# Finer start of the kernel: the first input tile and the vector table each loaded in two parts

A Trainium2 kernel in raw Bass, reviewed for correctness before it was run.

## The reference

~~~python
import math
import jax, jax.numpy as jnp
from jax import lax
import numpy as np
D_MODEL = 1024
BATCH = 1
SEQ = 512
DEPTH = 2
DEC_BATCH = 1
DEC_SEQ = 512
PAST_LEN = 128
N_MIXERS = 2
N_A_LAYERS = (DEPTH + 1) // 2
N_B_LAYERS = DEPTH // 2
HEAD_DIM = 64
DILATION_PAIRS = ((128, 1), (512, 4), (2048, 16))
N_GROUPS_A = len(DILATION_PAIRS)
HEADS_PER_GROUP = 4
N_HEADS_A = N_GROUPS_A * HEADS_PER_GROUP
ATTN_WIDTH = N_HEADS_A * HEAD_DIM
CHUNK = 128
GATE_WIDTH = D_MODEL
N_SPATIAL_GROUPS = 8
SPATIAL_GROUP_WIDTH = GATE_WIDTH // N_SPATIAL_GROUPS
D_FF = 2816
CONV_WIDTH = 3
EPS = 1e-6
NEG_INF = -1e30
kernel_name = 'hybrid_dilated_attn_chunk_gmlp_encoder'
def rmsnorm(x, g):
    xf = x.astype(jnp.float32)
    y = xf * lax.rsqrt(jnp.mean(xf * xf, axis=-1, keepdims=True) + EPS)
    return (y * g.astype(jnp.float32)).astype(x.dtype)
def alibi_slopes(n):
    return jnp.exp2(-8.0 * jnp.arange(1, n + 1, dtype=jnp.float32) / n)
def _dilated_group(q, k, v, r, half, slopes):
    B, S, H, Dh = q.shape
    L = S // r
    blk = half
    nblk = -(-L // blk)
    Lp = nblk * blk
    pad = Lp - L
    def by_residue(t):
        return t.reshape(B, L, r, H, Dh).transpose(0, 2, 1, 3, 4)
    qr, kr, vr = by_residue(q), by_residue(k), by_residue(v)
    qb = jnp.pad(qr, ((0, 0), (0, 0), (0, pad), (0, 0), (0, 0))).reshape(B, r, nblk, blk, H, Dh)
    def windows(t):
        tp = jnp.pad(t, ((0, 0), (0, 0), (blk, pad + blk), (0, 0), (0, 0)))
        parts = [tp[:, :, o * blk:o * blk + Lp].reshape(B, r, nblk, blk, H, Dh) for o in range(3)]
        return jnp.concatenate(parts, axis=3)
    kw, vw = windows(kr), windows(vr)
    s = jnp.einsum('brnihd,brnmhd->brnhim', qb, kw, preferred_element_type=jnp.float32) * (Dh ** -0.5)
    qi = jnp.arange(blk)[:, None]
    km = jnp.arange(3 * blk)[None, :]
    rel = km - blk - qi
    key_pos = jnp.arange(nblk)[:, None] * blk - blk + jnp.arange(3 * blk)[None, :]
    valid = (jnp.abs(rel) <= half)[None] & ((key_pos >= 0) & (key_pos < L))[:, None, :]
    dist = (r * jnp.abs(rel)).astype(jnp.float32)
    s = s - slopes.astype(jnp.float32)[:, None, None] * dist
    s = jnp.where(valid[:, None], s, NEG_INF)
    lse = jax.nn.logsumexp(s, axis=-1)
    p = jnp.exp(s - lse[..., None]).astype(v.dtype)
    o = jnp.einsum('brnhim,brnmhd->brnihd', p, vw)
    o = o.reshape(B, r, Lp, H, Dh)[:, :, :L].transpose(0, 2, 1, 3, 4).reshape(B, S, H, Dh)
    lse = lse.transpose(0, 1, 2, 4, 3).reshape(B, r, Lp, H)[:, :, :L].transpose(0, 2, 1, 3).reshape(B, S, H)
    return o, lse
def dilated_attention_mixer(h, w_qkv, g_q, g_k, w_o):
    B, S, _ = h.shape
    qkv = h @ w_qkv
    q, k, v = jnp.split(qkv, 3, axis=-1)
    q = rmsnorm(q.reshape(B, S, N_HEADS_A, HEAD_DIM), g_q)
    k = rmsnorm(k.reshape(B, S, N_HEADS_A, HEAD_DIM), g_k)
    v = v.reshape(B, S, N_HEADS_A, HEAD_DIM)
    slopes = alibi_slopes(N_HEADS_A)
    outs, lses = [], []
    for g, (w, r) in enumerate(DILATION_PAIRS):
        sl = slice(g * HEADS_PER_GROUP, (g + 1) * HEADS_PER_GROUP)
        o, l = _dilated_group(q[:, :, sl], k[:, :, sl], v[:, :, sl], r, w // (2 * r), slopes[sl])
        outs.append(o)
        lses.append(l)
    alpha = jax.nn.softmax(jnp.stack(lses, axis=0), axis=0)
    o = jnp.concatenate([outs[g] * alpha[g][..., None].astype(outs[g].dtype) for g in range(N_GROUPS_A)], axis=2)
    return o.reshape(B, S, ATTN_WIDTH) @ w_o
def chunk_gmlp_mixer(h, w_in, g_v, w_s, b_s, w_out):
    B, S, _ = h.shape
    z = jax.nn.gelu(h @ w_in)
    u, v = jnp.split(z, 2, axis=-1)
    v = rmsnorm(v, g_v)
    vc = v.reshape(B, S // CHUNK, CHUNK, N_SPATIAL_GROUPS, SPATIAL_GROUP_WIDTH)
    s = jnp.einsum('gpq,bnqgc->bnpgc', w_s, vc) + b_s.T[:, :, None]
    return (u * s.reshape(B, S, GATE_WIDTH)) @ w_out
def conv_gated_ffn(h, w_up, conv_w, conv_b, w_down):
    a = h @ w_up
    C = a.shape[-1]
    a = lax.conv_general_dilated(a, conv_w[:, None, :].astype(a.dtype), window_strides=(1,),
                                 padding=((CONV_WIDTH // 2, CONV_WIDTH // 2),),
                                 dimension_numbers=('NWC', 'WIO', 'NWC'),
                                 feature_group_count=C) + conv_b
    gate, val = jnp.split(a, 2, axis=-1)
    return (jax.nn.silu(gate) * val) @ w_down
def trunk(x, attn_norm_g, attn_w_qkv, attn_q_norm_g, attn_k_norm_g, attn_w_o,
          gmlp_norm_g, gmlp_w_in, gmlp_v_norm_g, gmlp_w_spatial, gmlp_b_spatial, gmlp_w_out,
          ffn_norm_g, ffn_w_up, ffn_conv_w, ffn_conv_b, ffn_w_down):
    for i in range(DEPTH):
        j = i // N_MIXERS
        if i % N_MIXERS == 0:
            x = x + dilated_attention_mixer(rmsnorm(x, attn_norm_g[j]), attn_w_qkv[j],
                                            attn_q_norm_g[j], attn_k_norm_g[j], attn_w_o[j])
        else:
            x = x + chunk_gmlp_mixer(rmsnorm(x, gmlp_norm_g[j]), gmlp_w_in[j], gmlp_v_norm_g[j],
                                     gmlp_w_spatial[j], gmlp_b_spatial[j], gmlp_w_out[j])
        x = x + conv_gated_ffn(rmsnorm(x, ffn_norm_g[i]), ffn_w_up[i], ffn_conv_w[i], ffn_conv_b[i], ffn_w_down[i])
    return x
def setup_inputs(seed: int = 0) -> dict:
    key = jax.random.key(seed)
    ks = jax.random.split(key, 18)
    f32 = jnp.float32
    def nrm(k, shape, scale):
        return jax.random.normal(k, shape, f32) * scale
    def gain(k, shape):
        return 1.0 + 0.02 * jax.random.normal(k, shape, f32)
    return {
        'x_prompt': nrm(ks[0], (BATCH, SEQ, D_MODEL), 1.0),
        'x_sample': nrm(ks[1], (DEC_BATCH, DEC_SEQ, D_MODEL), 1.0),
        'attn_norm_g': gain(ks[2], (N_A_LAYERS, D_MODEL)),
        'attn_w_qkv': nrm(ks[3], (N_A_LAYERS, D_MODEL, 3 * ATTN_WIDTH), D_MODEL ** -0.5),
        'attn_q_norm_g': gain(ks[4], (N_A_LAYERS, HEAD_DIM)),
        'attn_k_norm_g': gain(ks[5], (N_A_LAYERS, HEAD_DIM)),
        'attn_w_o': nrm(ks[6], (N_A_LAYERS, ATTN_WIDTH, D_MODEL), ATTN_WIDTH ** -0.5),
        'gmlp_norm_g': gain(ks[7], (N_B_LAYERS, D_MODEL)),
        'gmlp_w_in': nrm(ks[8], (N_B_LAYERS, D_MODEL, 2 * GATE_WIDTH), D_MODEL ** -0.5),
        'gmlp_v_norm_g': gain(ks[9], (N_B_LAYERS, GATE_WIDTH)),
        'gmlp_w_spatial': nrm(ks[10], (N_B_LAYERS, N_SPATIAL_GROUPS, CHUNK, CHUNK), CHUNK ** -0.5),
        'gmlp_b_spatial': gain(ks[11], (N_B_LAYERS, N_SPATIAL_GROUPS, CHUNK)),
        'gmlp_w_out': nrm(ks[12], (N_B_LAYERS, GATE_WIDTH, D_MODEL), GATE_WIDTH ** -0.5),
        'ffn_norm_g': gain(ks[13], (DEPTH, D_MODEL)),
        'ffn_w_up': nrm(ks[14], (DEPTH, D_MODEL, 2 * D_FF), D_MODEL ** -0.5),
        'ffn_conv_w': nrm(ks[15], (DEPTH, CONV_WIDTH, 2 * D_FF), CONV_WIDTH ** -0.5),
        'ffn_conv_b': nrm(ks[16], (DEPTH, 2 * D_FF), 0.02),
        'ffn_w_down': nrm(ks[17], (DEPTH, D_FF, D_MODEL), D_FF ** -0.5),
    }
def reference(x_prompt, x_sample, attn_norm_g, attn_w_qkv, attn_q_norm_g, attn_k_norm_g, attn_w_o,
              gmlp_norm_g, gmlp_w_in, gmlp_v_norm_g, gmlp_w_spatial, gmlp_b_spatial, gmlp_w_out,
              ffn_norm_g, ffn_w_up, ffn_conv_w, ffn_conv_b, ffn_w_down):
    y_prompt = trunk(x_prompt, attn_norm_g, attn_w_qkv, attn_q_norm_g, attn_k_norm_g, attn_w_o,
                     gmlp_norm_g, gmlp_w_in, gmlp_v_norm_g, gmlp_w_spatial, gmlp_b_spatial, gmlp_w_out,
                     ffn_norm_g, ffn_w_up, ffn_conv_w, ffn_conv_b, ffn_w_down)
    y_sample = trunk(x_sample, attn_norm_g, attn_w_qkv, attn_q_norm_g, attn_k_norm_g, attn_w_o,
                     gmlp_norm_g, gmlp_w_in, gmlp_v_norm_g, gmlp_w_spatial, gmlp_b_spatial, gmlp_w_out,
                     ffn_norm_g, ffn_w_up, ffn_conv_w, ffn_conv_b, ffn_w_down)
    return (y_prompt, y_sample)
_drawn_inputs = setup_inputs
def setup_inputs(seed=0):
    import zlib
    import numpy as np
    out = dict(_drawn_inputs(seed))
    spreads = {}
    factors = {'attn_norm_g': 8.0,
     'attn_q_norm_g': 8.0,
     'attn_k_norm_g': 8.0,
     'gmlp_norm_g': 3.43,
     'gmlp_v_norm_g': 24.827,
     'gmlp_b_spatial': 24.855,
     'ffn_conv_b': 11.968,
     'ffn_norm_g': 8.0}
    for name, (base, spread) in spreads.items():
        noise = np.random.default_rng([zlib.crc32(name.encode()), seed]).standard_normal(out[name].shape)
        drawn = base * np.exp(spread * noise) if base else spread * noise
        out[name] = __import__('jax').numpy.asarray(drawn.astype(out[name].dtype))
    for name, factor in factors.items():
        out[name] = (out[name] * factor).astype(out[name].dtype)
    return out
~~~

## The kernel before

This version passed the check below.

Parts that the change does not touch are left out, as marked.

~~~python
from contextlib import ExitStack
import concourse.bass as bass
from concourse import mybir
F32 = mybir.dt.float32
F32R = mybir.dt.float32r
ACT = mybir.ActivationFunctionType
ALU = mybir.AluOpType
AX_X = mybir.AxisListType.X
ds = bass.ds
P = 128
D = 1024
S = 512
KD = D // P
NS = 2
HD = 64
AW = 768
KO = AW // P
R = 4
FF = 2816
FT = FF // P
NLAYER = 2
EPS = 1e-6
QK_TILES = 2 * KO
VH = AW // 2
GH = D // 2
NT = S // P
SLOPES = [2.0 ** (-8.0 * (h + 1) / 12) for h in range(12)]
KEYS = S + 2 * P
NUNIT = NS * 4 * R
UP_QK = 0
UP_U = UP_QK + QK_TILES * NS
DN_QKN = 0
DN_WO = DN_QKN + QK_TILES * NS
DN_ST2 = DN_WO + KD * NS
DN_WOUT = DN_ST2 + 4
WT_QK = 0
WT_WO = WT_QK + QK_TILES
WT_U = WT_WO + KD
WT_WOUT = WT_U + KD
P1, P2, P6, P5, P7, P3, P4 = range(7)
A11, A12, A21, A22, S1, S2, S4, S3 = range(8)
WEIGHT = (A11, A12, S2, S1, S3, S4, A22)
OPENS = (True, True, False, True, False, False, False)
NOP = 7
NUP = FT
PLAIN = 3
NWIN = NUP - PLAIN
HALFK = 4
ORDER = tuple((j, q) for j in range(NUP) for q in range(4 if j < PLAIN else NOP))
POS = {jq: n for n, jq in enumerate(ORDER)}
NENT = len(ORDER)
RING = 4
READY = {P1: 4, P5: 5, P2: 9, P6: 10, P3: 11, P7: 12, P4: 13}
NB = 13
NADD = 4 * PLAIN + 3 * NWIN
NSWEEP = 2
NTILE = NSWEEP * FT
GROUPS = tuple((4 * w + m, s) for w in range(NSWEEP) for s in range(NS) for m in range(4))
# ... lines 59 to 61 left out
BANKS = 4
def build(nc, xT, w_qkv, w_o, w_in, w_out, w_up, w_down, wsT, bs, vec, dist, squares, yT):
    with ExitStack() as ctx:
        def sem(name):
            return ctx.enter_context(nc.semaphore(name))
# ... lines 67 to 77 left out
        NV = vec.shape[1]
        v_sb, at = place("vectors", [P, NV], F32, at)
        eps, at = place("eps", [P, 2], F32, at)
        rstd_col, at = place("rstd_col", [P, NS, NT], F32, at)
# ... lines 82 to 90 left out
        act1_at = at
        act1h, at = place("act1h", [P, KD, NS, S], F32R, at)
        act1l, at = place("act1l", [P, KD, NS, S], F32R, at)
        act2_at = at
        act2h, at = place("act2h", [P, KD, NS, S], F32R, at)
        act2l, at = place("act2l", [P, KD, NS, S], F32R, at)
        r_at = at
        KB = 1024
        actP = (act1h, act1l)
        actQ = (act2h, act2l)
        qk, at = place("qk", [P, QK_TILES, NS, S], F32, act2_at)
# ... lines 102 to 127 left out
        for layer, u_at, d_at in ((0, act2_at, act1_at), (1, act1_at, act2_at)):
# ... lines 129 to 131 left out
            spl_at = (0, 4, 8, 12) if layer == 0 else (16, 20, 0, 4)
            spl = [place(f"spl{n}{q}", [P, 2, HALFK, P], F32R, r_at + a * KB)[0] for q, a in enumerate(spl_at)]
            sums, _ = place("sums" + n, [P, 4, HALFK, P], F32, r_at + (16 if layer == 0 else 8) * KB)
            b_at = {P1: d_at, P2: d_at + 16 * KB, P5: d_at + 32 * KB, P6: u_at, P7: u_at + 16 * KB,
# ... lines 136 to 151 left out
        t1, u2 = rstd[:, 0], rstd[:, 1]
        hidden = nc.dram_tensor("hidden_kept", (NLAYER, FT, P, NS, S), F32).ap()
        x_kept = nc.dram_tensor("x_kept", (NLAYER, KD, P, NS * S), F32).ap()
        u_sb, at = place("u", [P, KD, NS, S], F32, act1_at)
        gv_sb, at = place("gv_tokens", [P, NS, NT, D], F32, at)
        gw, at = place("gw", [P, 4, 2, GH], F32R, r_at)
        gwh, gwl = gw[:, :, 0], gw[:, :, 1]
        u_first_ld = [place(f"u_first_ld{q}", [P, KD, P], F32, act1_at + (2 + 3 * q) * NS * S * 4)[0]
                      for q in range(2)]
        u_first = [place(f"u_first{q}", [P, 2, KD, P], F32R, act1_at + (3 + 3 * q) * NS * S * 4)[0]
                   for q in range(2)]
        squares2 = ffn_mem[0]["yg"]
        mwh, at = place("mwh", [P, 2, KD, P], F32R, r_at)
        mwl, at = place("mwl", [P, 2, KD, P], F32R, at)
        ws_sb, at = place("ws_sb", [P, KD, P], F32, r_at + 18 * KB)
        bs_sb, at = place("bs_sb", [P, KD, P], F32, at)
        gws, _ = place("gws", [P, 4, GH], F32, at)
        mws, at = place("mws", [P, 2, KD, P], F32, at)
        assert at <= nc.sbuf_usable_end
        bank = ctx.enter_context(nc.psum_tensor("bank", [P, 8, S], F32))
        bank_flat = bank[:].rearrange("p b n -> p (b n)")
        G_ATTN, G_GMLP, G_FFN, G_V, G_QK = 0, 8, 16, 32, 40
        CW, CB = 52, 52 + NLAYER * 3 * 2 * FT
        def col(c):
            return v_sb[:, ds(c, 1)]
        const_ld = sem("const_ld")
        mat_ld = sem("mat_ld")
        dist_ld = sem("dist_ld")
        gml_ld = sem("gml_ld")
        x_ld = [sem(f"x_ld{k}") for k in range(KD)]
        x_first_ld = sem("x_first_ld")
        x_first_hi = sem("x_first_hi")
        x_first_lo = sem("x_first_lo")
        eps_set = sem("eps_set")
        up_mm = sem("up_mm")
        up_ev = sem("up_ev")
        dn_mm = sem("dn_mm")
        dn_ev = sem("dn_ev")
        qk_ld = [sem(f"qk_ld{q}") for q in range(2)]
        wt_ld = [sem(f"wt_ld{q}") for q in range(2)]
        wt_hi = sem("wt_hi")
        wt_split = sem("wt_split")
        vs_ld = [sem(f"vs_ld{q}") for q in range(4)]
        vs_hi = sem("vs_hi")
        vs_split = sem("vs_split")
        vs_used = sem("vs_used")
        v_mm = sem("v_mm")
        v_ev = sem("v_ev")
        raw_ld = [sem(f"raw_ld{q}") for q in range(2)]
        w_sum = sem("w_sum")
        sp_hi = sem("sp_hi")
        sp_lo = sem("sp_lo")
        prod = sem("prod")
# ... lines 205 to 285 left out
            return z_sb[:, n % 3] if n % 3 < 2 else z2_sb
        def banks(j):
            z = j % 2
            return 5 * z, 5 * z + 1, 5 * z + 2, 3 + z
        def raw_landed(layer, j):
            return 32 * (layer * NUP // 2 + j // 2 + 1)
        NPASS = 4
        NSLAB = NPASS * KD
        NSLAB_V = 2 * KD
        V_ORDER = ((0, 0), (1, 1), (2, 2), (3, 3), (4, None), (5, 4), (6, None), (7, 5), (None, 6), (None, 7))
        @block.sync
        def _(sp):
            w_qk = w_qkv.rearrange("(k p) n -> p k n", p=P)
            w_o_v = w_o.rearrange("(k p) n -> p k n", p=P)
            w_in_v = w_in.rearrange("(k p) n -> p k n", p=P)
            w_out_v = w_out.rearrange("(k p) n -> p k n", p=P)
            def slabs(stage, w, c0, width, n0, halves, others):
                for sl in range(len(halves) * KD):
                    half, k = halves[sl // KD], sl % KD
                    if sl >= 4:
                        sp.wait_ge(vs_split, n0 + sl - 3)
                    sp.dma_start(stage[:, sl % 4], w[:, k, c0 + half * width:c0 + (half + 1) * width]) \
                        .then_inc(vs_ld[sl % 4], 16)
                    others(sl)
            def with_v_slab(sl):
                if sl == 0:
                    sp.dma_start(x[:, 0, 0], xT[0, :, 0]).then_inc(x_first_ld, 16)
                    sp.dma_start(x[:, 0, 1], xT[0, :, 1]).then_inc(x_ld[0], 16)
                for k in {1: (1,), 2: (2,), 3: (3, 4, 5, 6, 7)}.get(sl, ()):
                    sp.dma_start(x[:, k], xT[k]).then_inc(x_ld[k], 16)
                if sl == 3:
                    for i, m in enumerate((ident, heads1, ones)):
                        sp.dma_start(m[:], squares[i]).then_inc(mat_ld, 16)
                if sl == 8:
                    qk_load(0)
                    qk_load(1)
            def qk_load(t):
                for h in range(2):
                    to = (h if t % 3 == 0 else 1 - h) * HD
                    c = t * P + h * HD
                    sp.dma_start(qws[:, t % 2, :, to:to + HD], w_qk[:, :, c:c + HD]).then_inc(qk_ld[t % 2], 16)
            slabs(vws, w_qk, 2 * AW, VH, 0, (0, 1), with_v_slab)
            for t in range(2, QK_TILES):
                sp.wait_ge(wt_split, t - 1)
                qk_load(t)
            sp.wait_ge(wt_split, QK_TILES)
            sp.dma_start(dist_sb[:], dist).then_inc(dist_ld, 16)
            sp.wait_ge(up_mm, UP_U)
            for q in range(2):
                sp.dma_start(ows[:, q], w_o_v[:, :, q * P:(q + 1) * P]).then_inc(wt_ld[q], 16)
            with sp.Fori(0, KD // 2 - 1) as j:
                for q in range(2):
                    sp.wait_ge(wt_split, j * 2 + (WT_WO + q + 1))
# ... lines 339 to 418 left out
            ffn_loads(1)
            for i, (m, s) in enumerate(GROUPS):
                sp.wait_ge(x_add, len(GROUPS) + i + 1)
                sp.dma_start(yT[m, :, s], x[:, m, s]).then_inc(stored, 16)
            sp.wait_ge(stored, 16 * KD * NS)
        @block.tensor
        def _(pe):
# ... lines 426 to 444 left out
                        last = mm(bank[:, 4 + n % 4, c:c + 1], sumsq[:, s, c * P:(c + 1) * P], ones[:, 0:1],
                                  start=True, stop=True)
                    last.then_inc(dn_mm, 1)
            def qk_group(n0, m0, r):
                q, s = r // 2, r % 2
                if s == 0:
                    pe.wait_ge(wt_split, m0 + (q + 1))
                up_group(n0 + r, r, qwh[:, q], qwl[:, q], actP, s)
            def qk_norm(n0, r):
                pe.wait_ge(qn_sq, n0 + (r + 1))
                pe.wait_ge(dn_ev, n0 + (DN_QKN + r + 1))
                b = bank[:, 4 + (DN_QKN + r) % 4]
                mm(b, heads1_r[:], sq_high[:], start=True, stop=False)
                mm(b, heads1_r[:], sq_low[:], start=False, stop=True).then_inc(dn_mm, 1)
            def v_tokens():
                for h in range(2):
                    for k in range(KD):
                        sl = KD * h + k
                        pe.wait_ge(vs_split, sl + 1)
                        for b in range(NS * NT):
                            s, c = b // NT, b % NT
                            if h == 0 and c == 0:
                                if k == 0 and s == 0:
                                    pe.wait_ge(x_first_lo, 1)
                                else:
                                    pe.wait_ge(xg_lo, k + 1)
                            if h and k == 0:
                                pe.wait_ge(v_ev, b + 1)
                                pe.wait_ge(v_row, b + 1)
                            if h == 0 and k == KD - 2 and b == NS * NT - 1:
                                pe.wait_ge(v_root, 1)
                            o = bank[:, b, 0:VH]
                            xh, xl = act1h[:, k, s, c * P:(c + 1) * P], act1l[:, k, s, c * P:(c + 1) * P]
                            mm(o, xh, vwh[:, sl % 4], start=(k == 0), stop=False, skip_group_check=True)
                            mm(o, xh, vwl[:, sl % 4], start=False, stop=False, skip_group_check=True)
                            last = mm(o, xl, vwh[:, sl % 4], start=False, stop=(k == KD - 1),
                                      skip_group_check=True)
                            if k == KD - 1:
                                if h == 0:
                                    pe.wait_ge(v_dg, s + 1)
                                    last = mm(bank[:, b, VH:S], ones[:], v_diag[:, s, c], start=True, stop=True,
                                              skip_group_check=True)
                                last.then_inc(v_mm, 1)
                        if k < KD - 1:
                            last.then_inc(vs_used, 1)
                        if h == 0 and k == KD - 3:
                            pe.wait_ge(mat_ld, 16 * 3)
                            pe.wait_ge(sq_add, KD)
                            for b in range(NS * NT):
                                s, c = b // NT, b % NT
                                last = mm(bank[:, NS * NT - 1, VH + b:VH + b + 1], sumsq[:, s, c * P:(c + 1) * P],
                                          ones[:, 0:1], start=False, stop=True, skip_group_check=True)
                            last.then_inc(v_stat, 1)
# ... lines 498 to 547 left out
            def scores(n):
# ... lines 549 to 554 left out
                if n >= 1:
                    pe.wait_ge(z_seg, 3 * n)
                mine = slice(rho * P, (rho + 1) * P)
                for g in range(3):
                    rows = slice(HD, P) if (j % 2) ^ (g > 0) else slice(0, HD)
                    qs = qk[rows, g + KO * (j // 2), s, mine]
                    k_tile = KO // 2 + g + KO * (j // 2)
# ... lines 562 to 577 left out
            def values(n):
# ... lines 579 to 585 left out
                pt = pT[:, n % 2]
                mine = slice(rho * P, (rho + 1) * P)
                b0, b1 = 4 + 2 * pair, 5 + 2 * pair
                rows = slice(HD * (j % 2), HD * (j % 2) + HD)
                def near(c):
                    return mm(bank[0:HD, b0, mine], vt[:, s, c, j * HD:(j + 1) * HD], pt[:, c * P:(c + 1) * P],
# ... lines 592 to 779 left out
        def slab_wait(eng, sl, n0):
            if sl < 4:
                return
            p, k = (sl - 4) // KD, (sl - 4) % KD
            if n0:
                used, mms, per = 2 * (KD - 1), NS * 2 * NT, NT
            else:
                used, mms, per = 0, 0, NS * NT
            if k == KD - 1:
                eng.wait_ge(v_mm, mms + (p + 1) * per)
            else:
                eng.wait_ge(vs_used, used + p * (KD - 1) + k + 1)
        @block.scalar
        def _(act):
            A = nc.scalar.activation
            def value(v):
                return v if isinstance(v, int) else act.snap(act.to_reg(v))
            def ring_hi(tile, stage, wh, used=None, q=None):
                q = tile % 2 if q is None else q
                if tile < QK_TILES:
                    act.wait_ge(qk_ld[q], (tile // 2) * 32 + 32)
                else:
                    act.wait_ge(wt_ld[q], ((tile - QK_TILES) // 2) * 16 + 16)
                if used is not None:
                    act.wait_ge(used[0], used[1])
                A(wh[:, q], stage[:, q], ACT.Copy).then_inc(wt_hi, 1)
            act.dma_start(v_sb[:], vec).then_inc(const_ld, 16)
            act.wait_ge(eps_set, 1)
            A(rstd_col[:, 0, 0:1], eps[:, 0:1], ACT.Copy).then_inc(table_ld, 1)
            act.wait_ge(const_ld, 16)
            def slab_hi(sl, stage, wh, n0):
                act.wait_ge(vs_ld[sl % 4], 16 * ((n0 + sl) // 4 + 1))
                slab_wait(act, sl, n0)
                A(wh[:, sl % 4], stage[:, sl % 4], ACT.Copy).then_inc(vs_hi, 1)
            def x_hi(k):
                if k == 0:
                    act.wait_ge(x_first_ld, 16)
                    A(act1h[:, 0, 0], x[:, 0, 0], ACT.Copy, scale=col(G_ATTN)).then_inc(x_first_hi, 1)
                    act.wait_ge(x_ld[0], 16)
                    A(act1h[:, 0, 1], x[:, 0, 1], ACT.Copy, scale=col(G_ATTN)).then_inc(xg_hi, 1)
                else:
                    act.wait_ge(x_ld[k], 16)
                    A(act1h[:, k], x[:, k], ACT.Copy, scale=col(G_ATTN + k)).then_inc(xg_hi, 1)
            for k, sl in V_ORDER:
                if sl is not None:
                    slab_hi(sl, vws, vwh, 0)
                if k is not None:
                    x_hi(k)
                    if k >= 4:
                        act.wait_ge(sq_add, k - 3)
                    A(xsq[:, k % 4], x[:, k], ACT.Square).then_inc(sq_done, 1)
            act.wait_ge(v_stat, 1)
            act.wait_ge(table_ld, 1)
            A(rstd_col[:].rearrange("p s c -> p (s c)"), bank[:, NS * NT - 1, VH:VH + NS * NT], ACT.Sqrt,
              scale=1.0 / D, bias=eps[:, 0:1]).then_inc(v_root, 1)
            def root(n, width):
                act.wait_ge(dn_mm, n + 1)
                b = bank[:, 4 + n % 4, 0:width]
                A(b, b, ACT.Sqrt, scale=1.0 / D, bias=eps[:, 0:1]).then_inc(st_sqrt, 1)
            def v_out(h, b):
                s, c = b // NT, b % NT
                if b == 0 and h == 0:
                    act.wait_ge(v_rec, 1)
                act.wait_ge(v_mm, NS * NT * h + b + 1)
                A(vt[:, s, c, h * VH:(h + 1) * VH], bank[:, b, 0:VH], ACT.Copy, scale=rstd_col[:, s, c:c + 1]) \
                    .then_inc(v_ev, 1)
                if h == 0:
                    A(rstd[:, s, c * P:(c + 1) * P], bank[:, b, VH:S], ACT.Copy).then_inc(v_row, 1)
            def token_ev(p, dst, width, func):
                half, s = p // 2, p % 2
                for c in range(NT):
                    act.wait_ge(v_mm, NS * 2 * NT + p * NT + c + 1)
                    A(dst[:, s, c, half * width:(half + 1) * width], bank[:, 4 * s + c, 0:width], func,
                      scale=rstd_col[:, s, c:c + 1]).then_inc(v_ev, 1)
            for sl in range(KD, NSLAB_V):
                if sl == KD + 4:
# ... lines 856 to 875 left out
            def qk_sqrt(n, r):
                act.wait_ge(dn_mm, n + (DN_QKN + 1))
                b = bank[:, 4 + (DN_QKN + r) % 4]
                A(b, b, ACT.Sqrt, scale=1.0 / HD, bias=eps[:, 0:1]).then_inc(qn_sqrt, 1)
            act.wait_ge(mat_ld, 16 * 3)
            A(heads1_r[:], heads1[:], ACT.Copy).then_inc(heads_set, 1)
# ... lines 882 to 888 left out
            def normed(n):
                act.wait_ge(z_rec, n + 1)
                z = z_buf(n)
                A(z, z, ACT.Copy, scale=smax[:, n % 3, 3:4]).then_inc(z_done, 1)
            for n in range(NUNIT + 3):
                u = n - 2
# ... lines 895 to 901 left out
                if n < NUNIT:
                    act.wait_ge(z_nmax, n + 1)
                    z = z_buf(n)
                    A(z, z, ACT.Exp, scale=HD ** -0.5, bias=smax[:, n % 3, 1:2],
                      accum_out=smax[:, n % 3, 2:3]).then_inc(z_exp, 1)
                if n in (0, 1, 2):
# ... lines 908 to 918 left out
                if u >= 0 and u % R == R - 1:
                    s, j = u // (4 * R), (u // R) % 4
                    pair = (u // R) % 2
                    rows = slice(HD * (j % 2), HD * (j % 2) + HD)
                    act.wait_ge(pv_mm, u + 1)
                    A(act1h[:, j, s], bank[:, 4 + 2 * pair], ACT.Copy).then_inc(o_hi, 1)
                    A(act1h[rows, 4 + j // 2, s], bank[rows, 5 + 2 * pair], ACT.Copy).then_inc(o_hi, 1)
            def wo_body(j, split):
                for q in range(2):
# ... lines 928 to 935 left out
            def resid_x(n, m, s, dst, gain, xg_n, sq_n, perm):
                added = value(n + (BANKS + 1))
                act.wait_ge(const_ld, 16)
                act.wait_ge(dn_ev, added)
                A(xv(m, s, True), xsum[:, perm].rearrange("p (r i) -> p r i", r=R), ACT.Copy).then_inc(x_nat, 1)
                back = value(xg_n + (1 - 8))
                act.wait_ge(const_ld, 16)
                act.wait_ge(x_nat, back)
                resid_n(m, s, dst, gain, sq_n)
# ... lines 945 to 947 left out
            def resid_hi(m, s, dst, gain):
                A(dst[0][:, ds(m, 1), s].rearrange("p o n -> p (o n)"), xv(m, s), ACT.Copy,
                  scale=col(m + gain)).then_inc(xg_hi, 1)
            def resid_sq(m, s, sq_n, square=sq[:]):
                before = value(sq_n)
                act.wait_ge(const_ld, 16)
                act.wait_ge(sq_add, before)
                A(square, xv(m, s), ACT.Square).then_inc(sq_done, 1)
# ... lines 956 to 960 left out
            def ffn(layer):
# ... lines 962 to 993 left out
                def mid(j, q):
                    tile = j + (FT if q % 2 else 0)
                    tap = CW + layer * 3 * 2 * FT + 2 * FT + tile
                    a, b, c, d = banks(j)
                    if j < PLAIN:
# ... lines 999 to 1005 left out
                    dst = (yg[:, 0], hb[:, 1], yg[:, 1], hb[:, 0])[q]
                    A(dst, bank[:, (b, d, c, a)[q]], ACT.Identity, scale=col(tap),
                      bias=col(CB + layer * 2 * FT + tile)).then_inc(cv_mid, 1)
                def gate(j, s):
                    act.wait_ge(cv_done, (u0 + j) * 4 + 2 * s + 1)
# ... lines 1011 to 1016 left out
                def first_jobs():
# ... lines 1018 to 1020 left out
                    act.wait_ge(st_col, layer + 1)
                    A(rstd_col[:].rearrange("p s c -> p (s c)"), bank[:, 6, 0:NS * NT], ACT.Sqrt, scale=1.0 / D,
                      bias=eps[:, 0:1]).then_inc(st_root, 1)
                    act.wait_ge(x_out, 16 * KD * (layer + 1))
                    act.wait_ge(xg_lo, KD + 32 * layer + 16)
                    for k in range(HALFK):
                        A(x[:, k, 1], x[:, k, 1], ACT.Copy, scale=col(G_FFN + layer * KD + k)).then_inc(b_gain, 1)
                    hi(5)
                    for s in range(NS):
# ... lines 1030 to 1116 left out
                    mid(NUP - 1, 3)
                    gate(NUP - 1, 1)
                    for n in range(3, NTILE):
                        tile_hi(n)
                        if layer == 0 and FT + 3 <= n < FT + 11:
                            next_hi(n - FT - 3)
                            next_square(n - FT - 3)
                    if layer == 0:
                        for i in range(4):
                            slab_hi(i, gws, gwh, NSLAB_V)
                        for i in range(8, 12):
                            next_hi(i)
                            next_square(i)
                        for i in range(12, 16):
                            next_square(i)
                        for i in range(12, 16):
                            next_hi(i)
                return before, first_jobs, up_job, down
            def rest_of_ffn(first_jobs, up_job, down):
                first_jobs()
                for j in range(PLAIN, NUP):
                    up_job(j)
                down()
            before, first_jobs, up_job, down = ffn(0)
            before()
            wo_body(KD // 2 - 1, False)
            rest_of_ffn(first_jobs, up_job, down)
            def v_norm(s):
                for c in range(NT):
                    for half in range(2):
                        n = s * 2 * NT + 2 * c + half
                        if n:
                            act.wait_ge(vv_ss, n)
                        A(sq[:], gv_sb[:, s, c, half * GH:(half + 1) * GH], ACT.Square,
                          accum_out=vss[:, s, c, half:half + 1]).then_inc(vv_ss, 1)
                act.wait_ge(vv_sum, s + 1)
                A(vrs[:, s], vrs[:, s], ACT.Sqrt, scale=1.0 / D, bias=eps[:, 0:1]).then_inc(vv_sqrt, 1)
            for sl in range(4, NSLAB):
                p, k = sl // KD, sl % KD
                if sl in (7, 8):
                    for i in range(2):
                        root(DN_ST2 + 2 * (sl - 7) + i, NT if i % 2 else S)
                if p == 1 and k == 3:
                    act.wait_ge(dn_ev, BANKS + DN_WOUT)
                if p >= 1 and k == 3:
                    token_ev(p - 1, gv_sb, GH, ACT.Gelu_apprx_tanh)
                if sl in (24, 25):
                    q = sl % 2
                    act.wait_ge(wt_ld[q], 16 * ((WT_U - QK_TILES) // 2) + 16)
                    A(u_first[q][:, 0], u_first_ld[q][:], ACT.Copy).then_inc(wt_hi, 1)
                slab_hi(sl, gws, gwh, NSLAB_V)
            act.wait_ge(v_ev, NPASS * NT + 3 * NT)
            v_norm(0)
# ... lines 1170 to 1199 left out
        def _(dve):
            V = nc.vector
# ... lines 1202 to 1204 left out
                return V.tensor_tensor(out, whole, f(high), ALU.subtract)
            def ring_lo(tile, stage, wh, wl):
                q = tile % 2
                dve.wait_ge(wt_hi, tile + 1)
                lo(wl[:, q], stage[:, q], wh[:, q]).then_inc(wt_split, 1)
            for i in range(BANKS):
                V.memset(smax[:, 0, i:i + 1], 0.0).then_inc(up_ev, 1)
            for i in range(BANKS):
                V.memset(smax[:, 1, i:i + 1], 0.0).then_inc(dn_ev, 1)
            V.memset(eps[:], EPS).then_inc(eps_set, 1)
            dve.wait_ge(const_ld, 16)
            def xg(out, xt, g, high):
                return V.scalar_tensor_tensor(out=out, in0=xt, scalar=g, in1=f(high), op0=ALU.mult,
                                              op1=ALU.subtract)
            def slab_lo(sl, stage, wh, wl, n0):
                dve.wait_ge(vs_hi, n0 + sl + 1)
                lo(wl[:, sl % 4], stage[:, sl % 4], wh[:, sl % 4]).then_inc(vs_split, 1)
            def input_square(k):
                dve.wait_ge(sq_done, k + 1)
                if k == 0:
                    V.tensor_copy(sumsq[:], xsq[:, 0]).then_inc(sq_add, 1)
                else:
                    dve.wait_ge(sq_add, k)
                    V.tensor_tensor(sumsq[:], sumsq[:], xsq[:, k % 4], ALU.add).then_inc(sq_add, 1)
            def x_lo(k):
                if k == 0:
                    dve.wait_ge(x_first_hi, 1)
                    xg(act1l[:, 0, 0], x[:, 0, 0], col(G_ATTN), act1h[:, 0, 0]).then_inc(x_first_lo, 1)
                    dve.wait_ge(xg_hi, 1)
                    xg(act1l[:, 0, 1], x[:, 0, 1], col(G_ATTN), act1h[:, 0, 1]).then_inc(xg_lo, 1)
                else:
                    dve.wait_ge(xg_hi, k + 1)
                    xg(act1l[:, k], x[:, k], col(G_ATTN + k), act1h[:, k]).then_inc(xg_lo, 1)
            for k, sl in V_ORDER:
                if sl is not None:
                    slab_lo(sl, vws, vwh, vwl, 0)
                if k is not None:
                    x_lo(k)
                    if k:
                        input_square(k - 1)
                elif sl == KD - 2:
                    input_square(KD - 1)
            def inverse(n, out, nst):
                dve.wait_ge(st_sqrt, nst + 1)
                width = out.shape[-1]
                V.reciprocal(out, bank[:, 4 + n % 4, 0:width]).then_inc(dn_ev, 1)
            dve.wait_ge(v_root, 1)
            V.reciprocal(rstd_col[:], rstd_col[:]).then_inc(v_rec, 1)
            dve.wait_ge(v_rec, 1)
            dve.wait_ge(mat_ld, 16 * 3)
            for s in range(NS):
                V.tensor_tensor(v_diag[:, s], ident[:].unsqueeze(1).to_broadcast([P, NT, P]),
                                rstd_col[:, s].unsqueeze(2).to_broadcast([P, NT, P]), ALU.mult).then_inc(v_dg, 1)
            for sl in range(KD, NSLAB_V):
# ... lines 1259 to 1262 left out
            def qk_norm(n, r, m):
# ... lines 1264 to 1268 left out
                V.scalar_tensor_tensor(out=qk[:, ds(m, 1), s].rearrange("p o n -> p (o n)"), in0=sumsq[:, s],
                                       scalar=col(m + G_QK), in1=b, op0=ALU.mult, op1=ALU.mult) \
                    .then_inc(dn_ev, 1)
            def qk_step(n0, m0, r, split, norm):
# ... lines 1273 to 1295 left out
            def unit(n):
# ... lines 1297 to 1304 left out
                z = z_buf(n)
                for g, (lo_, hi_, blk) in enumerate(((0, 4, 3 - rho), (4, 5, 7), (5, 6, 8))):
                    c = slice(lo_ * P, hi_ * P)
                    src = bank_flat[:, c]
                    V.scalar_tensor_tensor(out=z[:, c], in0=dist_sb[:, blk:blk + hi_ - lo_]
# ... lines 1310 to 1319 left out
            for n in range(NUNIT + 4):
# ... lines 1321 to 1333 left out
                if 2 <= n <= 5:
                    g, h = n // 2 - 1, n % 2
                    half = slice(h * S // 2, (h + 1) * S // 2)
                    dve.wait_ge(qn_sqrt, QK_TILES * NS - 1 + g)
                    V.reciprocal(bank[:, 6 + g, half], bank[:, 6 + g, half]).then_inc(qn_half, 1)
                if n in (4, 6):
                    g = n // 2 - 2
                    dve.wait_ge(qn_half, 2 * g + 2)
                    V.scalar_tensor_tensor(out=qk[:, QK_TILES - 1, g], in0=sumsq[:, g],
                                           scalar=col(G_QK + QK_TILES - 1), in1=bank[:, 6 + g],
                                           op0=ALU.mult, op1=ALU.mult).then_inc(dn_ev, 1)
                u = n - 4
                if u >= 0 and u % R == R - 1:
                    s, j = u // (4 * R), (u // R) % 4
                    pair = (u // R) % 2
                    rows = slice(HD * (j % 2), HD * (j % 2) + HD)
                    dve.wait_ge(o_hi, 2 * (u // R) + 2)
                    lo(act1l[:, j, s], bank[:, 4 + 2 * pair], act1h[:, j, s]).then_inc(o_lo, 1)
                    lo(act1l[rows, 4 + j // 2, s], bank[rows, 5 + 2 * pair], act1h[rows, 4 + j // 2, s]) \
                        .then_inc(o_lo, 1)
            def tile(t, m, s):
                return t[:, ds(m, 1), s].rearrange("p o n -> p (o n)")
            def resid_lo(m, s, dst, gain, xg_n):
                dve.wait_ge(xg_hi, xg_n + 1)
                xg(tile(dst[1], m, s), tile(x, m, s), col(m + gain), tile(dst[0], m, s)).then_inc(xg_lo, 1)
            def wo_body(j, split):
                for r in range(4):
# ... lines 1361 to 1378 left out
            def ffn(layer):
# ... lines 1380 to 1388 left out
                def norm(k, s, r):
                    V.scalar_tensor_tensor(out=x[:, k, s], in0=x[:, k, s], scalar=col(G_FFN + layer * KD + k), in1=r,
                                           op0=ALU.mult, op1=ALU.mult).then_inc(b_norm, 1)
                def part(o, src, n):
# ... lines 1393 to 1400 left out
                def scaled(j, half):
                    a, b, c, d = banks(j)
                    done(j, (A12, A22)[half])
                    for s, e in enumerate(((b, c), (d, a))[half]):
                        V.tensor_tensor(bank[:, e], bank[:, e], rstd[:, s ^ half], ALU.mult).then_inc(c_add, 1)
                def c11(j):
# ... lines 1407 to 1420 left out
                def taps(j, q):
                    n = (u0 + j) * 4 + q
                    tap = CW + layer * 3 * 2 * FT + j + (FT if q % 2 else 0)
                    a, b, c, d = banks(j)
                    src = bank[:, (b, d, c, a)[q]]
                    dst = (yg[:, 0], hb[:, 1], yg[:, 1], hb[:, 0])[q]
                    dve.wait_ge(cv_mid, n + 1)
                    V.scalar_tensor_tensor(out=dst[:, 1:S], in0=src[:, 0:S - 1], scalar=col(tap),
                                           in1=dst[:, 1:S], op0=ALU.mult, op1=ALU.add).then_inc(cv_left, 1)
                    dve.wait_ge(cv_left, n + 1)
                    V.scalar_tensor_tensor(out=dst[:, 0:S - 1], in0=src[:, 1:S], scalar=col(tap + 4 * FT),
                                           in1=dst[:, 0:S - 1], op0=ALU.mult, op1=ALU.add).then_inc(cv_done, 1)
                def gated_hidden(j, s):
# ... lines 1434 to 1545 left out
                    gated_hidden(NUP - 1, 1)
                    gated_hidden(NUP - 1, 0)
                    for n in range(3, NTILE):
                        tile_lo(n)
                        if n == FT + 1:
                            for i in range(8):
                                evict(i)
                        if layer == 0 and FT + 3 <= n < FT + 11:
                            next_input(n - FT - 3)
                    if layer == 0:
                        for i in range(4):
                            slab_lo(i, gws, gwh, gwl, NSLAB_V)
                    for i in range(8, 16):
                        evict(i)
                    if layer == 0:
                        for i in range(8, 16):
                            next_input(i)
                return before, first_jobs, up_job, down
            def rest_of_ffn(first_jobs, up_job, down):
                first_jobs()
                for j in range(PLAIN, NUP):
                    up_job(j)
                down()
            before, first_jobs, up_job, down = ffn(0)
            before()
            wo_body(KD // 2 - 1, False)
            rest_of_ffn(first_jobs, up_job, down)
            for sl in range(4, NSLAB):
                if sl in (8, 9):
                    s = sl - 8
                    inverse(DN_ST2 + 2 * s, rstd[:, s], 2 * s)
                    dve.wait_ge(st_sqrt, 2 * s + 2)
                    V.reciprocal(rstd_col[:, s], bank[:, 4 + (DN_ST2 + 2 * s + 1) % 4, 0:NT]) \
                        .then_inc(dn_ev, 1)
                if sl in (24, 25):
                    q = sl % 2
                    dve.wait_ge(wt_hi, WT_U + q + 1)
                    lo(u_first[q][:, 1], u_first_ld[q][:], u_first[q][:, 0]).then_inc(wt_split, 1)
                slab_lo(sl, gws, gwh, gwl, NSLAB_V)
            def v_norm(s):
                dve.wait_ge(vv_ss, 8 * (s + 1))
                V.tensor_tensor(vrs[:, s], vss[:, s, :, 0], vss[:, s, :, 1], ALU.add).then_inc(vv_sum, 1)
                dve.wait_ge(vv_sqrt, s + 1)
                V.reciprocal(vrs[:, s], vrs[:, s]).then_inc(vv_rec, 1)
                dve.wait_ge(vv_rec, s + 1)
                for c in range(NT):
                    V.tensor_scalar(gv_sb[:, s, c], gv_sb[:, s, c], vrs[:, s, c:c + 1], None, ALU.mult) \
                        .then_inc(vv_done, 1)
            v_norm(0)
            v_norm(1)
            def u_evict(t):
                for s in range(NS):
                    n = u_group(t) + s
# ... lines 1599 to 1602 left out
            def gated(t, s):
# ... lines 1604 to 1608 left out
                V.scalar_tensor_tensor(out=st, in0=bank[:, n % 4].rearrange("p (c n) -> p c n", c=NT),
                                       scalar=col(G_V + t),
                                       in1=bs_sb[:, t:t + 1].to_broadcast([P, NT, P]),
                                       op0=ALU.mult, op1=ALU.add).then_inc(up_ev, 1)
# ... lines 1613 to 1657 left out
        def _(pool):
            G = nc.gpsimd
# ... lines 1660 to 1710 left out
            ffn(0)
            for i, (m, s) in enumerate(GROUPS):
                add(SQ_2 + i, m, s, squares2[:, i % 2])
            for r in range(4):
# ... lines 1715 to 1717 left out
def kernel(x_prompt, x_sample, attn_norm_g, attn_w_qkv, attn_q_norm_g, attn_k_norm_g, attn_w_o,
# ... lines 1719 to 1725 left out
    xs = np.stack([np.asarray(x_prompt)[0], np.asarray(x_sample)[0]])
    xT = c(xs.reshape(NS, S // R, R, KD, P).transpose(3, 4, 0, 2, 1).reshape(KD, P, NS, S))
    def cols(a):
        return np.asarray(a).reshape(-1, P).T
    gq = np.tile(np.asarray(attn_q_norm_g)[0], 2)[:, None]
    gk = np.tile(np.asarray(attn_k_norm_g)[0], 2)[:, None]
    vec = c(np.concatenate(
        [cols(attn_norm_g), cols(gmlp_norm_g), cols(ffn_norm_g), cols(gmlp_v_norm_g)]
        + ([gq] * (KO // 2) + [gk] * (KO // 2)) * 2 + [cols(ffn_conv_w), cols(ffn_conv_b)], axis=1))
# ... lines 1735 to 1753 left out
    arrays = dict(
        xT=xT, w_qkv=wqkv, w_o=wo, w_in=c(np.asarray(gmlp_w_in)[0]),
        w_out=c(np.asarray(gmlp_w_out)[0]), w_up=c(np.asarray(ffn_w_up)), w_down=c(np.asarray(ffn_w_down)),
        wsT=wsT, bs=bs, vec=vec, dist=dist, squares=squares)
    nc = bacc.Bacc("TRN2", target_bir_lowering=False, num_devices=1)
    args = {n: nc.dram_tensor(n, a.shape, F32, kind="ExternalInput").ap() for n, a in arrays.items()}
    yT = nc.dram_tensor("yT", (KD, P, NS, S), F32, kind="ExternalOutput").ap()
# ... lines 1761 to 1765 left out
~~~

## The change

The change shortens the time before the first matmul. The first half-tile of x arrives in two DMAs, 128 tokens and then 384, and ScalarE, VectorE and TensorE step through the two pieces so that token block 0 can start as soon as its own columns are split into high and low parts. The vector table is also cut in two: the 52 gain columns needed at once stay on `const_ld`, while the convolution taps and biases move to a new semaphore `taps_ld`. ScalarE and VectorE wait for `taps_ld` only before the first feed-forward layer's jobs.

~~~diff
--- before.py
+++ after.py
@@ -174,8 +174,9 @@
         CW, CB = 52, 52 + NLAYER * 3 * 2 * FT
         def col(c):
             return v_sb[:, ds(c, 1)]
         const_ld = sem("const_ld")
+        taps_ld = sem("taps_ld")
         mat_ld = sem("mat_ld")
         dist_ld = sem("dist_ld")
         gml_ld = sem("gml_ld")
         x_ld = [sem(f"x_ld{k}") for k in range(KD)]
@@ -308,9 +309,10 @@
                         .then_inc(vs_ld[sl % 4], 16)
                     others(sl)
             def with_v_slab(sl):
                 if sl == 0:
-                    sp.dma_start(x[:, 0, 0], xT[0, :, 0]).then_inc(x_first_ld, 16)
+                    sp.dma_start(x[:, 0, 0, 0:P], xT[0, :, 0, 0:P]).then_inc(x_first_ld, 16)
+                    sp.dma_start(x[:, 0, 0, P:S], xT[0, :, 0, P:S]).then_inc(x_first_ld, 16)
                     sp.dma_start(x[:, 0, 1], xT[0, :, 1]).then_inc(x_ld[0], 16)
                 for k in {1: (1,), 2: (2,), 3: (3, 4, 5, 6, 7)}.get(sl, ()):
                     sp.dma_start(x[:, k], xT[k]).then_inc(x_ld[k], 16)
                 if sl == 3:
@@ -467,8 +469,10 @@
                                 if k == 0 and s == 0:
                                     pe.wait_ge(x_first_lo, 1)
                                 else:
                                     pe.wait_ge(xg_lo, k + 1)
+                            if h == 0 and k == 0 and b == 1:
+                                pe.wait_ge(x_first_lo, 2)
                             if h and k == 0:
                                 pe.wait_ge(v_ev, b + 1)
                                 pe.wait_ge(v_row, b + 1)
                             if h == 0 and k == KD - 2 and b == NS * NT - 1:
@@ -802,9 +806,10 @@
                     act.wait_ge(wt_ld[q], ((tile - QK_TILES) // 2) * 16 + 16)
                 if used is not None:
                     act.wait_ge(used[0], used[1])
                 A(wh[:, q], stage[:, q], ACT.Copy).then_inc(wt_hi, 1)
-            act.dma_start(v_sb[:], vec).then_inc(const_ld, 16)
+            act.dma_start(v_sb[:, 0:CW], vec[:, 0:CW]).then_inc(const_ld, 16)
+            act.dma_start(v_sb[:, CW:NV], vec[:, CW:NV]).then_inc(taps_ld, 16)
             act.wait_ge(eps_set, 1)
             A(rstd_col[:, 0, 0:1], eps[:, 0:1], ACT.Copy).then_inc(table_ld, 1)
             act.wait_ge(const_ld, 16)
             def slab_hi(sl, stage, wh, n0):
@@ -812,10 +817,11 @@
                 slab_wait(act, sl, n0)
                 A(wh[:, sl % 4], stage[:, sl % 4], ACT.Copy).then_inc(vs_hi, 1)
             def x_hi(k):
                 if k == 0:
-                    act.wait_ge(x_first_ld, 16)
-                    A(act1h[:, 0, 0], x[:, 0, 0], ACT.Copy, scale=col(G_ATTN)).then_inc(x_first_hi, 1)
+                    for i, c in enumerate((slice(0, P), slice(P, S))):
+                        act.wait_ge(x_first_ld, 16 * i + 16)
+                        A(act1h[:, 0, 0, c], x[:, 0, 0, c], ACT.Copy, scale=col(G_ATTN)).then_inc(x_first_hi, 1)
                     act.wait_ge(x_ld[0], 16)
                     A(act1h[:, 0, 1], x[:, 0, 1], ACT.Copy, scale=col(G_ATTN)).then_inc(xg_hi, 1)
                 else:
                     act.wait_ge(x_ld[k], 16)
@@ -1139,8 +1145,9 @@
                 down()
             before, first_jobs, up_job, down = ffn(0)
             before()
             wo_body(KD // 2 - 1, False)
+            act.wait_ge(taps_ld, 16)
             rest_of_ffn(first_jobs, up_job, down)
             def v_norm(s):
                 for c in range(NT):
                     for half in range(2):
@@ -1227,10 +1234,11 @@
                     dve.wait_ge(sq_add, k)
                     V.tensor_tensor(sumsq[:], sumsq[:], xsq[:, k % 4], ALU.add).then_inc(sq_add, 1)
             def x_lo(k):
                 if k == 0:
-                    dve.wait_ge(x_first_hi, 1)
-                    xg(act1l[:, 0, 0], x[:, 0, 0], col(G_ATTN), act1h[:, 0, 0]).then_inc(x_first_lo, 1)
+                    for i, c in enumerate((slice(0, P), slice(P, S))):
+                        dve.wait_ge(x_first_hi, i + 1)
+                        xg(act1l[:, 0, 0, c], x[:, 0, 0, c], col(G_ATTN), act1h[:, 0, 0, c]).then_inc(x_first_lo, 1)
                     dve.wait_ge(xg_hi, 1)
                     xg(act1l[:, 0, 1], x[:, 0, 1], col(G_ATTN), act1h[:, 0, 1]).then_inc(xg_lo, 1)
                 else:
                     dve.wait_ge(xg_hi, k + 1)
@@ -1568,8 +1576,9 @@
                 down()
             before, first_jobs, up_job, down = ffn(0)
             before()
             wo_body(KD // 2 - 1, False)
+            dve.wait_ge(taps_ld, 16)
             rest_of_ffn(first_jobs, up_job, down)
             for sl in range(4, NSLAB):
                 if sl in (8, 9):
                     s = sl - 8
~~~

## The check

The check is the build for the chip, then a run in the instruction-level simulator with its race detector on. The run must end, and the outputs must be finite and agree with the reference within bounds. The ways it can end:

A. it passes
B. a data race: two accesses to the same memory (SBUF, PSUM or DRAM) that nothing orders, a PSUM bank conflict among them
C. a semaphore race: a wait that different increments can meet, or an increment or clear that is not ordered with a wait and can change what the wait sees
D. deadlock or hang: instructions wait on each other for ever, whether the build finds the cycle, the simulator stops, or the run times out
E. NaN or inf turns up in an output or on the way
F. wrong values: finite, but they differ from the reference by more than the check allows
G. a read of memory that was never written or still holds another tile's data, or an access out of bounds
H. the build refuses the kernel: no space, an operand or instruction that the hardware rules do not allow, or a check of the builder such as low-precision accumulation
I. the chip stops the program with an error

## The review, before the run

**Least trusted place: `x_first_ld`.** SP now issues two DMAs back to back, `x[:, 0, 0, 0:P]` and `x[:, 0, 0, P:S]`. Each ends in `.then_inc(x_first_ld, 16)`, and no wait stands between them. ScalarE waits `act.wait_ge(x_first_ld, 16 * i + 16)`: 16 before it reads columns 0:128, then 32 before it reads 128:512.

The wait for 32 is sound, because it needs every increment of both transfers. The wait for 16 is not tied to the first transfer. The DMA page of the Trainium skill says that a DMA's 16 is made of separate increments from up to 16 engines that finish independently, and that two DMAs in flight on one semaphore can meet a wait before the earlier one has landed. Ten increments of the first and six of the second also make 16. Sharing the SP queue does not order the completions.

ScalarE could then read `x[:, 0, 0, 0:P]` while part of it is still arriving. VectorE inherits the same ordering through `x_first_hi`, since its `xg` reads `x` too. A race detector that asks which increments satisfy a wait should report the 16.

The visible code avoids this pattern elsewhere:
- `x_ld` has one semaphore per k, and the old code kept `x_first_ld` apart from `x_ld[0]`.
- `vs_ld` has four semaphores, and slab sl+4 is not issued before `vs_split` shows slab sl consumed.
- `qk_ld` takes two DMAs per tile, but its wait covers both (`(tile // 2) * 32 + 32`).
- `mat_ld` and `stored` are awaited only at their totals.

The intermediate wait on `x_first_ld` is new in kind.

**Downstream counts for the first tile.**
- ScalarE increments `x_first_hi` twice. VectorE waits 1 and then 2, and increments `x_first_lo` twice.
- TensorE waits `x_first_lo` at 1 for b = 0, which reads columns 0:128. It waits at 2 before b = 1, and b = 2, 3 follow in program order.
- b = 4 (s = 1) still waits `xg_lo` at 1, and the `xg_hi`/`xg_lo` totals are unchanged.
- The Square of `x[:, 0]` comes after ScalarE's waits for 32 and for `x_ld[0]`, so it is covered.

**Vector table.**
- `CW` is 52, and the gains end with `G_QK` + 12 = 52, so the first part holds every gain column.
- `NV` = 52 + 264 + 88 = 404, so the second part holds all taps and biases. The two destinations are disjoint.
- `const_ld` still ends at 16, so the repeated `act.wait_ge(const_ld, 16)` lines hold.
- `taps_ld` has one DMA and one target, 16.
- The visible users of tap columns are `mid` on ScalarE and `taps` on VectorE. These belong to the up jobs, which run in `rest_of_ffn` after the new wait. Layer 1 comes later on the same engines.
- The hidden bodies of `before()` and of the GpSimd block might read a tap column early.

**Deadlock.** Both taps waits are met by a DMA that ScalarE issues at its start and that depends on nothing. All new waits are reachable from the increments counted above.

**Shapes and layouts.** `x[:, 0, 0, c]`, `act1h[:, 0, 0, c]` and `act1l[:, 0, 0, c]` are [128, 128] and then [128, 384] on both sides. The DMA rows are contiguous in their last dimension.

**Uninitialised memory and numerics.** The two column ranges together cover 0:512 of all three buffers. The arithmetic per element is unchanged. PSUM use and the `start` flags are untouched.

If the simulator completed the two DMAs strictly in order and its detector accepted queue order, the version would pass. A detector that ignored the semaphore but tracked memory could instead report the read of `x` against the first DMA's write.

Chances: A 11%, B 7%, C 77%, D 1%, E 1%, F 1%, G 1%, H 1%, I 0%.

Forecast: C

## The result

The version failed with a semaphore race.

~~~text
SemaphoreRace: Activation (I-10877) waits for semaphore $113 x_first_ld >= 16, which can be met by SP (I-201) (incremented it to 16) and also by SP (I-202) (incremented it to 32): on hardware the wait may pass after either.
~~~

## The repair

A later version passed the same check. Against the failing version:

~~~diff
--- before.py
+++ after.py
@@ -174,19 +174,19 @@
         CW, CB = 52, 52 + NLAYER * 3 * 2 * FT
         def col(c):
             return v_sb[:, ds(c, 1)]
         const_ld = sem("const_ld")
         taps_ld = sem("taps_ld")
         mat_ld = sem("mat_ld")
         dist_ld = sem("dist_ld")
         gml_ld = sem("gml_ld")
         x_ld = [sem(f"x_ld{k}") for k in range(KD)]
-        x_first_ld = sem("x_first_ld")
+        x_first_ld = [sem(f"x_first_ld{q}") for q in range(2)]
         x_first_hi = sem("x_first_hi")
         x_first_lo = sem("x_first_lo")
         eps_set = sem("eps_set")
         up_mm = sem("up_mm")
         up_ev = sem("up_ev")
         dn_mm = sem("dn_mm")
         dn_ev = sem("dn_ev")
         qk_ld = [sem(f"qk_ld{q}") for q in range(2)]
         wt_ld = [sem(f"wt_ld{q}") for q in range(2)]
@@ -304,20 +304,20 @@
                 for sl in range(len(halves) * KD):
                     half, k = halves[sl // KD], sl % KD
                     if sl >= 4:
                         sp.wait_ge(vs_split, n0 + sl - 3)
                     sp.dma_start(stage[:, sl % 4], w[:, k, c0 + half * width:c0 + (half + 1) * width]) \
                         .then_inc(vs_ld[sl % 4], 16)
                     others(sl)
             def with_v_slab(sl):
                 if sl == 0:
-                    sp.dma_start(x[:, 0, 0, 0:P], xT[0, :, 0, 0:P]).then_inc(x_first_ld, 16)
-                    sp.dma_start(x[:, 0, 0, P:S], xT[0, :, 0, P:S]).then_inc(x_first_ld, 16)
+                    sp.dma_start(x[:, 0, 0, 0:P], xT[0, :, 0, 0:P]).then_inc(x_first_ld[0], 16)
+                    sp.dma_start(x[:, 0, 0, P:S], xT[0, :, 0, P:S]).then_inc(x_first_ld[1], 16)
                     sp.dma_start(x[:, 0, 1], xT[0, :, 1]).then_inc(x_ld[0], 16)
                 for k in {1: (1,), 2: (2,), 3: (3, 4, 5, 6, 7)}.get(sl, ()):
                     sp.dma_start(x[:, k], xT[k]).then_inc(x_ld[k], 16)
                 if sl == 3:
                     for i, m in enumerate((ident, heads1, ones)):
                         sp.dma_start(m[:], squares[i]).then_inc(mat_ld, 16)
                 if sl == 8:
                     qk_load(0)
                     qk_load(1)
@@ -813,19 +813,19 @@
             A(rstd_col[:, 0, 0:1], eps[:, 0:1], ACT.Copy).then_inc(table_ld, 1)
             act.wait_ge(const_ld, 16)
             def slab_hi(sl, stage, wh, n0):
                 act.wait_ge(vs_ld[sl % 4], 16 * ((n0 + sl) // 4 + 1))
                 slab_wait(act, sl, n0)
                 A(wh[:, sl % 4], stage[:, sl % 4], ACT.Copy).then_inc(vs_hi, 1)
             def x_hi(k):
                 if k == 0:
                     for i, c in enumerate((slice(0, P), slice(P, S))):
-                        act.wait_ge(x_first_ld, 16 * i + 16)
+                        act.wait_ge(x_first_ld[i], 16)
                         A(act1h[:, 0, 0, c], x[:, 0, 0, c], ACT.Copy, scale=col(G_ATTN)).then_inc(x_first_hi, 1)
                     act.wait_ge(x_ld[0], 16)
                     A(act1h[:, 0, 1], x[:, 0, 1], ACT.Copy, scale=col(G_ATTN)).then_inc(xg_hi, 1)
                 else:
                     act.wait_ge(x_ld[k], 16)
                     A(act1h[:, k], x[:, k], ACT.Copy, scale=col(G_ATTN + k)).then_inc(xg_hi, 1)
             for k, sl in V_ORDER:
                 if sl is not None:
                     slab_hi(sl, vws, vwh, 0)
~~~

## Why

**The fault.** In `with_v_slab`, at `sl == 0`, SP issues two DMAs one after the other on one semaphore:

`sp.dma_start(x[:, 0, 0, 0:P], xT[0, :, 0, 0:P]).then_inc(x_first_ld, 16)`

`sp.dma_start(x[:, 0, 0, P:S], xT[0, :, 0, P:S]).then_inc(x_first_ld, 16)`

SP waits for nothing between them, so both transfers can be in flight together. On ScalarE, `x_hi(0)` waits in a two-trip loop with `act.wait_ge(x_first_ld, 16 * i + 16)`. Trip i = 0 waits for 16 and trip i = 1 waits for 32.

**How the message comes about.** The semaphore starts at 0 and receives 16 from each DMA, 32 in all. If SP's DMAs are credited in issue order, the first takes it to 16 and the second to 32. The message gives those values for I-201 and I-202.

The wait for 16 is meant to stand for the first DMA, yet 16 is also the whole increment of the second. Nothing makes the first DMA finish before the second adds to the count. The detector therefore finds two increments that can meet one wait: "on hardware the wait may pass after either". The threshold of 16 occurs only in trip i = 0, so that is the wait named.

The wait for 32 needs both increments in full, and the message does not name it. The version before the change had one DMA on `x_first_ld` and one wait for 16, so the total and the target were equal.

**The repair.** Three edits act together:
- `x_first_ld = [sem(f"x_first_ld{q}") for q in range(2)]` makes two semaphores.
- The DMAs increment `x_first_ld[0]` and `x_first_ld[1]`.
- ScalarE waits with `act.wait_ge(x_first_ld[i], 16)`.

Each semaphore now has one DMA, a total of 16 and a target of 16. A wait can pass only when its own piece has landed. This cures the ordering and does more than silence the check, because the read of columns 0:128 now depends on the DMA that writes them.

The overlap that the change wanted is kept, since SP still waits for nothing between the two transfers.

**Lines that have nothing to do with it.** The repair leaves the other edits as they were:
- the split of the vector table, `taps_ld` and its two waits;
- `x_first_hi` and `x_first_lo`, each raised twice;
- TensorE's `pe.wait_ge(x_first_lo, 2)` before b = 1.

The repaired version passed with all of them in place. `x_first_hi` and `x_first_lo` also have intermediate targets on a shared semaphore, but all increments of each come from compute instructions of one engine. The check did not object to them.

**What the evidence does not settle.** The result printed is the semaphore race alone, so it does not show whether the failing version's values would have been right in the simulator. Another repair would be for SP to wait for the first DMA before issuing the second. That should also remove the ambiguity, at the cost of the overlap (not run).

## On a chip

Yes, it could do harm: the Trainium skill's DMA page says that a DMA's 16 is a sum of increments from engines that finish independently, and it records stale partitions seen on trn2 when two DMAs in flight shared a semaphore. Here ScalarE could copy columns 0:128 of `x[:, 0, 0]` while some partitions still hold old bytes. How often that would happen for these transfers is not shown.

## The review in hindsight

The forecast was C, and the review named the semaphore, the two DMAs and the wait that the tool later reported. The deciding step was to compare each wait target with the total that the semaphore could reach. It found that the wait for 16 "is not tied to the first transfer", and it then rejected queue order as an excuse: "Sharing the SP queue does not order the completions."

Comparing this with `vs_ld`, `qk_ld` and `mat_ld` helped, because it separated gated or total waits from an intermediate wait on ungated DMAs.

One small gap is in that comparison. It does not mention `act.wait_ge(x_out, 16 * KD * (layer + 1))`, which is also awaited below its final total in layer 0. The lines that issue those DMAs are left out, so the review could not have settled that case, and the forecast did not depend on it. Its reading of the table split and of the `x_first_lo` counts agrees with the repaired version, which passed with those lines unchanged.

## What to carry to other kernels

When one DMA is split into several so that a consumer can start early, look at the semaphore as well as the slices. If several transfers in flight add to one semaphore, any target below their full sum can be met while one of them has still not landed. Give each piece that is awaited alone its own semaphore, or make the issuer wait for the full count of one piece, or for a signal that follows the consumer's wait for it (as `vs_split` does for `vs_ld`), before it issues the next. Issue order on one queue does not take the place of any of these.
